# A change to a kernel

A Trainium2 kernel in Tile. Each change is traced through the code before it is run; then its result is given, and at the end why.

## The inputs

From the reference program:

~~~python
D_MODEL = 1024
BATCH = 1
SEQ = 512
DEPTH = 2
GRID_W = 64
CTX_LEN = 256
Q_BLOCK = 128
EPS = 1e-6
ROPE_BASE = 10000.0
H_A = 8
Q_LORA = 384
KV_LORA = 256
NOPE_A = 64
ROPE_A = 32
V_A = 64
H_B = 4
DH_B = 64
V_B = 2 * DH_B
D_FF = 2816
CONV_W = 3
QKV_B = H_B * 2 * DH_B
IN_W = Q_LORA + KV_LORA + ROPE_A + 3 * QKV_B + 2 * D_MODEL
N_EVEN = (DEPTH + 1) // 2
N_ODD = DEPTH // 2
POOL_WINDOWS = (2, 4, 8, 16)
POOL_GROUPS = 4
POOL_WIDTH = D_MODEL // 2
POOL_GDIM = POOL_WIDTH // POOL_GROUPS
SGU_GROUPS = 4
SGU_WIDTH = D_MODEL // 2
SGU_GDIM = SGU_WIDTH // SGU_GROUPS
SGU_CHUNK = 128
EVEN_IN = POOL_WIDTH + 2 * SGU_WIDTH
EVEN_MIX = POOL_WIDTH + SGU_WIDTH
NSA_HEADS = 8
NSA_KV_GROUPS = 2
NSA_HPG = NSA_HEADS // NSA_KV_GROUPS
NSA_HEAD_DIM = 64
NSA_WIDTH = NSA_HEADS * NSA_HEAD_DIM
NSA_KV_WIDTH = NSA_KV_GROUPS * NSA_HEAD_DIM
CMP_BLOCK = 32
CMP_STRIDE = 16
CMP_HIDDEN = 128
SEL_BLOCK = 64
SEL_TOPK = 16
WINDOW = 512
FORCE_SCORE = 1.0e4
ROPE_THETA = 500000.0
def setup_inputs(seed=0):
    out = dict(first_inputs(seed))
    for name, value in second_inputs(seed + 1).items():
        if name != "x":
            out[name + "_2"] = value
    return out
def setup_inputs(seed=0):
    import zlib
    import numpy as np
    out = dict(_drawn_inputs(seed))
    spreads = {}
    factors = {'g_mix': 8.0,
     'g_ffn': 3.745,
     'g_q': 8.0,
     'g_kv': 8.0,
     'lam_q1': 7.201,
     'lam_k1': 8.0,
     'lam_q2': 6.692,
     'lam_k2': 7.873,
     'g_sub': 8.0,
     'conv_b': 8.0,
     'ev_sgu_ln_b_2': 6.504,
     'od_cmp_k_pos_2': 8.0}
    for name, (base, spread) in spreads.items():
        noise = np.random.default_rng([zlib.crc32(name.encode()), seed]).standard_normal(out[name].shape)
        drawn = base * np.exp(spread * noise) if base else spread * noise
        out[name] = __import__('jax').numpy.asarray(drawn.astype(out[name].dtype))
    for name, factor in factors.items():
        out[name] = (out[name] * factor).astype(out[name].dtype)
    return out
~~~

## The kernel

This version passes the check below. Parts that the changes do not touch are left out, as marked.

~~~python
import contextlib
import itertools
import math
import numpy as np
import concourse.bass as bass
import concourse.tile as tile
from concourse import mybir
F32 = mybir.dt.float32
F32R = mybir.dt.float32r
I32 = mybir.dt.int32
BF16 = mybir.dt.bfloat16
AF = mybir.ActivationFunctionType
# ... lines 13 to 28 left out
COLS = {}
# ... lines 30 to 226 left out
class Build:
    def __init__(self, nc, tc, io, stop=None):
        self.nc, self.tc, self.io, self.stop = nc, tc, io, stop
    def col(self, name, j=0, n=1):
        c0, _ = COLS[name]
# ... lines 232 to 236 left out
        raw = self.wp.tile([128, 1024], F32, name="wraw", tag="raw", bufs=self.nw[0])
# ... lines 238 to 243 left out
            hi = self.wp.tile([128, 1024], F32R, name="whi", tag="whi", bufs=self.nw[1])
# ... lines 245 to 250 left out
        return self.tc.high_priority(offset=n) if n else contextlib.nullcontext()
    def split(self, dst, src, rows=slice(0, 128), c=slice(None), scale=None, srows=None):
# ... lines 253 to 261 left out
    def mm(self, out, w, x, wcols, xcols, first, last, wrows=slice(0, 128), xrows=slice(0, 128)):
        nc = self.nc
        for i, (a, b) in enumerate(((0, 0), (0, 1), (1, 0))):
            nc.tensor.matmul(out, w[a][wrows, wcols], x[b][xrows, xcols], start=first and i == 0,
                             stop=last and i == 2)
# ... lines 267 to 295 left out
    def psJ(self):
        return self.pp.tile([128, 1024], F32, name="psJ", tag="J", bufs=self.banks[0])
    def psM(self):
        return self.pp.tile([128, 512], F32, name="psM", tag="M", bufs=self.banks[1])
    @contextlib.contextmanager
    def psum(self, *banks):
        with self.tc.tile_pool(name="pp", bufs=1, space=PSUM) as pp:
# ... lines 303 to 338 left out
        for _ in g:
            pass
    def beside(self, main, side):
        for _ in main:
# ... lines 343 to 353 left out
    def finish(self, units, K, ks, segs, take, chain, pace, nxt=(), end=None):
        nxt = iter(nxt)
        for c in segs:
            side = iter(()) if c is segs[0] else chain(segs[0])
            for i, (m, w, w0) in enumerate(units):
# ... lines 359 to 363 left out
                if c is segs[0] and i % self.W["nxt"] == 0:
                    for ap in itertools.islice(nxt, 1):
                        self.ahead.append(self.weights(ap, spare=True))
            self.run_all(side)
        self.tail = itertools.chain(chain(segs[1]), end() if end else ())
# ... lines 369 to 371 left out
    def square(self, st, x, c, last, scale=1.0):
        nc = self.nc
        if st["acc"] is None:
            if self.joint:
                st["acc"], st["last"] = self.t3(), self.t3()
            else:
                both = self.p4.tile([128, 2, T], F32, name="stat", tag="u4", bufs=self.n4)
                st["acc"], st["last"] = both[:, 0], both[:, 1]
# ... lines 380 to 385 left out
    def sums(self, st, c):
        ps = self.psM()
        n = (c.stop - c.start) // 128
        for t in range(n):
            tc = slice(c.start + t * 128, c.start + t * 128 + 128)
            for i, x in enumerate((st["acc"], st["last"])):
                self.nc.tensor.matmul(ps[:, t:t + 1], x[:, tc], self.ones, start=i == 0, stop=i == 1)
        return ps[:, :n], n
    def spread(self, r, n):
        row = self.psM()
        self.rowcast(row, r, n)
        return row[:, :n * 128]
    def ada(self, l, order, conds, slot):
        nc = self.nc
        for i, j in enumerate(order):
# ... lines 401 to 405 left out
    def ada_block(self, l, j, cnd, raw, pool=False):
        nc = self.nc
        m = self.mod[cnd][l][:, j:j + 1]
        if pool:
            nc.gpsimd.tensor_mul(raw, raw, self.silu[cnd])
            nc.scalar.activation(raw, raw, AF.Copy, scale=0.5, accum_out=m)
# ... lines 412 to 414 left out
    def step(self, n=1):
        for _ in range(n):
# ... lines 417 to 422 left out
    def silus(self, conds=(0, 1)):
        new = lambda: self.p4.tile([128, 1024], F32, name="silu", tag="p4", bufs=self.n4)
# ... lines 425 to 427 left out
    def silu_row(self, cnd):
        nc, c = self.nc, self.silu[cnd]
        nc.sync.dma_start(c, self.io["cvec"][cnd:cnd + 1, :].to_broadcast([128, 1024]))
        nc.scalar.activation(self.junk, c, AF.Tanh, scale=0.5)
        nc.vector.scalar_tensor_tensor(c, self.junk, 1.0, c, op0=ALU.add, op1=ALU.mult)
    def rstd_cols(self, X, c, n):
# ... lines 434 to 440 left out
        ps = self.psM()
        for t in range(n // 128):
            tc = slice(t * 128, t * 128 + 128)
            for i, x in enumerate((acc, s)):
                nc.tensor.matmul(ps[:, t:t + 1], x[:, tc], self.ones, start=i == 0, stop=i == 1)
        return self.rsqrt(ps[:, :n // 128], n // 128, 1.0 / D, EPS)
    def lin(self, ps, w, H, n, nk=KD, w0=0, wm=128, rows=128):
# ... lines 448 to 456 left out
    def gates(self, l, H, n, pre, out, apart=0):
# ... lines 458 to 462 left out
        def part(i, j, pieces, get):
            t = self.t3()
            def done(c0, c1, ps):
                nc.scalar.activation(t[:, c0:c1], ps, AF.Tanh, scale=0.5)
                if len(out) == j:
                    out.append(self.dp.tile([128, TJ], F32, name="gate", tag="gate", bufs=2 * KD))
# ... lines 469 to 481 left out
        for i, (j, pieces) in enumerate(jobs):
            yield from part(i, j, pieces, pre[i][0][0][0] if i < len(pre) else None)
    def values(self, get, nk, H, heads):
        nc = self.nc
        V = [self.p6.tile([128, 6, heads, 2, 128 // heads], F32R, name="V", tag="u6", bufs=self.n6) for _ in range(4)]
        p = self.psJ()
        outs = [self.psM() for _ in range(4)] + [p[:, :512], p[:, 512:]]
        for k in range(nk):
# ... lines 490 to 493 left out
            for t in range(6):
                self.mm(outs[t], x, w, slice(t * 128, t * 128 + 128), wc, k == 0, k == nk - 1)
                if t % 3 == 2:
                    yield
        for t in range(6):
            for h in range(4):
                src = outs[t][:, h * 128:h * 128 + 128].rearrange("p (a b) -> p a b", a=heads)
                nc.scalar.activation(V[h][:, t, :, 0], src, AF.Copy)
                nc.vector.tensor_sub(V[h][:, t, :, 1], src, V[h][:, t, :, 0].bitcast(F32))
            yield
        return V
    def project(self, w, H, n, done, nk=KD, w0=0, pieces=((0, T), (T, TJ))):
        for c0, c1 in pieces:
            if c0 >= n:
                continue
            ps = self.psM()
            for k in range(nk):
                wc = slice(w0 + k * 128, w0 + k * 128 + 128)
                self.mm(ps[:, :c1 - c0], w, self.parts(H[k]), wc, slice(c0, c1), k == 0, k == nk - 1)
                yield
            done(c0, c1, ps[:, :c1 - c0])
    def spill(self, t, n):
        d = self.dp.tile([128, TJ], F32, name="heads", tag="heads", bufs=8)
        self.nc.gpsimd.dma_start(d[:, :n], t[:, :n])
        return d
    def turns(self, P):
        nc = self.nc
        ready = None
        for kt in range(7):
            now = None
            if kt < 6:
                ps = self.psM()
                for t in range(4):
                    nc.tensor.transpose(ps[:, t * 128:t * 128 + 128], P[t][:, kt * 128:kt * 128 + 128], self.ident)
                now = self.p4.tile([128, 2, 512], F32R, name="pt", tag="p4", bufs=self.n4)
                self.split(now, ps)
            yield kt - 1, ready
            ready = now
    def turn_ctx(self, P):
        nc = self.nc
        ps = self.psM()
        for kt in range(2):
            for t in range(2):
                nc.tensor.transpose(ps[:, kt * 256 + t * 128:kt * 256 + t * 128 + 128],
                                    P[:, t * 256 + kt * 128:t * 256 + kt * 128 + 128], self.ident)
        pt = self.p4.tile([128, 2, 512], F32R, name="pt", tag="p4", bufs=self.n4)
        self.split(pt, ps)
        return pt
    def b_setup(self, nq):
        nc = self.nc
        self.qb = [self.u6() for _ in range(2)]
# ... lines 545 to 547 left out
        self.b = [{} for _ in range(H_B)]
    def b_roped(self, w, H, n):
        nc = self.nc
        t, s = self.t3(), self.t3()
        def done(c0, c1, ps):
            if c0:
                nc.scalar.activation(t[:, c0:c1], ps, AF.Copy)
# ... lines 555 to 561 left out
    def b_project(self, l, h, H, nq):
# ... lines 563 to 567 left out
        for half, r in ((0, lo), (1, up)):
            nc.scalar.activation(qa[lo, half, :nq], t[r, :nq], AF.Copy)
            nc.scalar.activation(qa[up, half, :nq], t[r, :nq], AF.Copy)
            nc.vector.tensor_sub(qb[r, half, :nq], t[r, :nq], qa[r, half, :nq].bitcast(F32))
# ... lines 572 to 575 left out
        for half, r, o in ((0, lo, up), (1, up, lo)):
            nc.scalar.activation(k[r, half], t[r], AF.Copy)
            nc.vector.tensor_sub(k[o, half], t[r], k[r, half].bitcast(F32))
        self.b[h].update(qa=qa, qb=qb, k=k)
        yield
    def b_score(self, ps, h, half, qs, keys):
        b = self.b[h]
        for i, q in enumerate((b["qa"], b["qb"])):
            for c0, c1 in keys:
                self.nc.tensor.matmul(ps[:, c0 - keys[0][0]:c1 - keys[0][0]], q[:, half, qs:qs + 128],
                                      b["k"][:, half, c0:c1], start=i == 0, stop=i == 1)
    def b_scores(self, l, h, nq):
# ... lines 588 to 600 left out
        for t in range(4):
            c = self.small()
            P = [self.t3() for _ in range(2)]
            for i in range(2):
                S = self.psJ()
# ... lines 606 to 614 left out
        if nq > T:
            Pc = [self.t3() for _ in range(2)]
            for t in range(2):
                S = self.psJ().rearrange("p (a b) -> p a b", a=2)
# ... lines 619 to 632 left out
    def b_values(self, l, h, V, nq):
# ... lines 634 to 636 left out
        o = self.psM()
        for kt, pt in self.turns(b["P"]):
            if pt is not None:
                self.mm(o, (V[:, kt, 0, 0], V[:, kt, 0, 1]), self.parts(pt), slice(0, 128), slice(0, T), kt == 0, kt == 5)
            yield
        nc.scalar.activation(ob[:, :T], o, AF.Copy)
        nc.scalar.activation(sq[:, :T], o, AF.Square)
        if nq > T:
            o = self.psM()
            pt = self.turn_ctx(b["Pc"])
            for kt in range(2):
                self.mm(o[:, :TC], (V[:, 4 + kt, 0, 0], V[:, 4 + kt, 0, 1]), self.parts(pt), slice(0, 128),
                        slice(kt * 256, kt * 256 + 256), kt == 0, kt == 1)
            nc.scalar.activation(ob[:, T:], o[:, :TC], AF.Copy)
# ... lines 651 to 653 left out
    def b_norm(self, l, h, nq):
# ... lines 655 to 658 left out
        ps = self.psM()
# ... lines 660 to 667 left out
        for c0, c1 in ((0, T), (T, TJ)):
            if c0 < nq:
                row = self.psM()
# ... lines 671 to 677 left out
    def a_inputs(self, l, H, nq):
        nc = self.nc
        raw, acc2 = [], self.t3()
# ... lines 681 to 692 left out
        def done(c0, c1, ps):
            if c0:
                nc.scalar.activation(kr[64:96, c0:c1], ps[64:96], AF.Copy)
# ... lines 696 to 700 left out
        ps = self.psM()
# ... lines 702 to 705 left out
        row = self.psJ()
# ... lines 707 to 714 left out
        kb = [self.u6() for _ in range(4)]
# ... lines 716 to 720 left out
        ps = self.psM()
# ... lines 722 to 757 left out
    def a_score(self, ps, h, qs, keys):
        q, k = self.a["q"][h], self.a["kb"][h % 4]
        for i, (x, y) in enumerate(((0, 0), (0, 1), (1, 0))):
# ... lines 761 to 763 left out
    def a_scores(self, h, nq):
        nc, a = self.nc, self.a
        a["P"][h] = []
        for t in range(4):
            S = self.psJ()
# ... lines 769 to 779 left out
        if nq > T:
            S = self.psJ().rearrange("p (a b) -> p a b", a=2)
# ... lines 782 to 796 left out
    def a_values(self, h, V, nq):
# ... lines 798 to 804 left out
        def done(o, c0, c1):
            nc.scalar.activation(s[:64, c0:c1], o[64:128, :c1 - c0], AF.Copy)
            nc.vector.tensor_add(oa[r, c0:c1], o[0:64, :c1 - c0], s[:64, c0:c1])
        o = self.psM()
        for kt, pt in self.turns(a["P"][h]):
            for b in range(2 if pt is not None else 0):
                nc.tensor.matmul(o, V[:, kt, i], pt[:, b], start=kt == 0 and b == 0, stop=kt == 5 and b == 1)
            yield
        done(o, 0, T)
        if nq > T:
            o = self.psM()
            pt = self.turn_ctx(a["Pc"][h])
            for kt in range(2):
                for b in range(2):
                    nc.tensor.matmul(o[:, :TC], V[:, 4 + kt, i], pt[:, b, kt * 256:kt * 256 + 256],
                                     start=kt == 0 and b == 0, stop=kt == 1 and b == 1)
# ... lines 821 to 825 left out
    def weave(*gens):
        live = [[0, i, *g] for i, g in enumerate(gens)]
        got = [None] * len(gens)
        while live:
            x = min(live, key=lambda x: x[4][0] + (x[4][1] - x[4][0]) * (x[0] + 0.5) / x[3] if len(x) > 4 else (x[0] + 0.5) / x[3])
            try:
                next(x[2])
                x[0] += 1
            except StopIteration as e:
                got[x[1]] = e.value
                live.remove(x)
        return got
    @staticmethod
    def part(gen, n):
        yield from itertools.islice(gen, n)
    def attention(self, l, H, nq, gates, per):
        io, weave = self.io, self.weave
        self.phase = 1
        V = weave((self.values(lambda k2: self.weights(io["w_in"][l, 16 + k2]), KD, H, 1), 20))[0]
        self.b_setup(nq)
        weave((self.b_project(l, 0, H, nq), 34))
        W = self.W
        ns, nv = (11, 8) if nq > T else (9, 7)
        for h in range(H_B):
# ... lines 850 to 861 left out
            weave(*[x for x in todo if x[1]])
        weave((self.b_values(l, H_B - 1, V[H_B - 1], nq), nv, W["bw"]), (inputs, n - W["ai"]),
# ... lines 864 to 866 left out
        weave((self.a_project(l, 0, nq), 16), (self.b_norm(l, H_B - 1, nq), 2, W["bn"]))
        V = weave((self.values(lambda k2: self.weights(io["w_va"][l]), 2, self.a["ckv"], 2), 10))[0]
        ns, nv = (5, 8) if nq > T else (4, 8)
        for h in range(H_A):
# ... lines 871 to 875 left out
            weave(*todo)
        OB = [b["o"] for b in self.b]
        merge_b = weave((self.merge_b(l, OB, nq), 5), (self.a_values(H_A - 1, V[3], nq), nv))[0]
# ... lines 879 to 882 left out
    def fetch_heads(self, src, n):
        out = []
        for d in src:
# ... lines 886 to 891 left out
    def merge_b(self, l, OB, n):
        ob = self.fetch_heads(OB, n)
        w = [self.weights(self.io["w_br"][l, m]) for m in range(2)]
        if n > T:
            pb = [self.out(n) for _ in range(2)]
        else:
            j = self.psJ()
            pb = [[(j[:, i * T:i * T + T], 0, T)] for i in range(2)]
        yield
        yield from self.prods([(pb[i], w[i], 512) for i in range(2)], ob, [slice(0, n)], range(4))
        return ob, w, pb
    def merge(self, l, OA, G, n, ob, w2, pb2, xsrc, segs, chain, nxt):
# ... lines 904 to 919 left out
        pa2 = [self.out(n, True) for _ in range(2)]
# ... lines 921 to 954 left out
        self.finish([(m, unit(m), 0) for m in range(5, KD)], M, range(KD), segs, take, chain(X, st), 4, nxt)
        return X
    def mod_chain(self, l, X, st, gain, sc, sh, H):
        nc = self.nc
        def chain(c):
            if not H:
                H.extend(self.uu() for _ in range(KD))
            mod = self.mod[c.start >= T][l]
            ps, n = self.sums(st, c)
            r = self.rsqrt(ps, n, 1.0 / D, EPS)
            a = self.small()
            nc.vector.scalar_tensor_tensor(a, mod[:, sc * 8:sc * 8 + 8], 1.0, self.col(f"{gain}{l}", 0, 8), op0=ALU.add,
                                           op1=ALU.mult)
            yield
            yield
            row = self.spread(r, n)
            for m in range(KD):
                t, u = self.tt(), H[m]
                nc.vector.scalar_tensor_tensor(t[:, c], X[m][:, c], a[:, m:m + 1], row, op0=ALU.mult, op1=ALU.mult)
                shc = mod[:, sh * 8 + m:sh * 8 + m + 1]
                nc.scalar.activation(u[:, 0, c], t[:, c], AF.Identity, bias=shc)
                nc.vector.scalar_tensor_tensor(u[:, 1, c], t[:, c], shc, u[:, 0, c].bitcast(F32), op0=ALU.add,
                                               op1=ALU.subtract)
                yield
        return chain
    def conv_ffn(self, l, H, X, n, segs, segs2, take, chain, nxt, end=None):
# ... lines 981 to 997 left out
        for k0, nk in BLOCKS:
            hid = []
            for j in range(k0, k0 + nk):
                ts = []
                for half in range(2):
                    if first:
                        pieces = first.pop(0)[0]
                    else:
                        w = self.weights(io["w_up"][l, 2 * j + half])
                        self.step(2)
                        pieces = self.out(n, half)
                        self.run_all(self.prods([(pieces, w, 0)], H, full))
                    ts.append(conv(j + half * NFF, pieces))
                ta, tb = ts
# ... lines 1012 to 1031 left out
        self.finish(self.halves(io["w_down"][l], unit), hid, range(4), segs2, take, chain, 2, nxt, end)
    def halves(self, src, unit):
        w = [self.weights(src[unit + i], spare=i == 3) for i in range(4)]
        return [(2 * i + h, w[i], 512 * h) for i in range(4) for h in range(2)]
    def lambdas(self):
        nc = self.nc
        self.nlam, self.gsub = [], []
        for l in range(L):
            t = self.t3()
            nc.sync.dma_start(t[:, :256], self.io["lam"][l:l + 1].rearrange("o a b -> o (a b)").to_broadcast([128, 256]))
# ... lines 1042 to 1051 left out
    def first_block(self):
# ... lines 1053 to 1055 left out
        X = [self.t3() for _ in range(KD)]
        for m in range(KD):
            nc.sync.dma_start(X[m][:, :T], io["xT"][m])
        def raw():
            return self.wp.tile([128, 1024], F32, name="araw", tag="raw", bufs=self.nw[0])
        def raw6():
            return self.p6.tile([128, 2 * TJ], F32, name="araw", tag="u6", bufs=self.n6)[:, :1024]
        def sixths(*which):
            return [s * 8 + j for s in which for j in range(8)]
        H = [self.u6() for _ in range(KD)]
# ... lines 1066 to 1078 left out
        def stats(cnd):
# ... lines 1080 to 1082 left out
            row = self.psM()
# ... lines 1084 to 1113 left out
        pre = [([(self.psM(), 0, T)], self.weights(io["w_in"][0, i]), 0) for i in range(3)]
# ... lines 1115 to 1119 left out
        for _ in self.prods(pre, H, [slice(0, T)]):
            next(ahead, None)
        lat, ctx, A, B = slice(0, T), slice(T, TJ), slice(0, TC), slice(TC, T)
        for l in range(L):
# ... lines 1124 to 1126 left out
            else:
                xs = []
                for m in range(KD):
                    d = self.dp.tile([128, T], F32, name="xs", tag="xs", bufs=KD)
                    nc.gpsimd.dma_start(d, X[m][:, :T])
                    xs.append(d)
                pre = self.first_units([io["w_in"][l, i] for i in range(3)], [[(self.psM(), 0, T)] for _ in range(3)])
                self.start(pre, H, [lat])
            G, done, per = [], self.W["g"][l][0], 16 if n > T else 8
            if l == 0:
                gates = self.gates(l, H, n, pre, G, self.W["ap0"])
                lone = self.W["ap0"] - 3
                self.weave((self.part(gates, 3 + 8 * lone), 8 * lone), (lead(KD), 8))
# ... lines 1140 to 1144 left out
            self.weave((self.part(gates, done), done), (self.side_steps(), 33))
# ... lines 1146 to 1164 left out
            if l == 0:
                self.silus()
                self.side = itertools.chain(self.ada(1, sixths(1, 0), (0, 1), raw),
# ... lines 1168 to 1180 left out
            else:
# ... lines 1182 to 1186 left out
                self.conv_ffn(l, H, X, n, segs, [A, B], take, S["chain"], [io["ev_in"][i] for i in range(5)])
# ... lines 1188 to 1191 left out
    def t2(self):
        return self.p2.tile([128, T], F32, name="t2", tag="t2", bufs=self.n2)
    def u4(self):
        return self.p4.tile([128, 2, T], F32R, name="u4", tag="u4", bufs=self.n4)
    def ps(self):
        return self.pp.tile([128, T], F32, name="ps", tag="ps", bufs=8)
    def state(self):
        return {"H": [self.u4() for _ in range(KD)], "row": self.t2(),
                "rc": self.sm.tile([128, 4], F32, name="rc", tag="rc", bufs=2)}
    def entry(self, X):
        nc = self.nc
        S, st, st2 = self.state(), self.stat(), self.stat()
# ... lines 1204 to 1208 left out
        def chain(c):
            ps, n = self.sums(st, c)
            r = self.rsqrt(ps, n, 1.0 / D, EPS)
            ps, n = self.sums(st2, c)
            v, r2 = self.small(), self.small()
            nc.vector.tensor_mul(v[:, :n], r, r)
            nc.vector.tensor_mul(v[:, :n], v[:, :n], ps)
            self.rsqrt(v[:, :n], n, 1.0 / D, EPS, r2[:, :n])
            t0 = c.start // 128
            nc.vector.tensor_mul(rc[:, t0:t0 + n], r2[:, :n], r)
            yield
            yield
            nc.scalar.activation(S["row"][:, c], self.spread(rc[:, t0:t0 + n], n), AF.Copy)
            row = self.spread(r, n)
            for m in range(KD):
                nc.vector.scalar_tensor_tensor(X[m][:, c], X[m][:, c], self.col("g_final", m), row, op0=ALU.mult,
                                               op1=ALU.mult)
                yield
        S["take"], S["chain"] = take, chain
        return S
    def border(self, X, M, st, post, pre):
        nc = self.nc
        S = self.state() if pre else {}
        stx = self.stat() if pre else None
        def chain(c):
            ps, n = self.sums(st, c)
            r = self.rsqrt(ps, n, 1.0 / D, EPS)
            yield
            yield
            row = self.spread(r, n)
            for m in range(KD):
                nc.vector.scalar_tensor_tensor(M[m][:, c], M[m][:, c], self.col(post, m), row, op0=ALU.mult, op1=ALU.mult)
                nc.vector.tensor_add(X[m][:, c], X[m][:, c], M[m][:, c])
                if pre:
                    self.split(S["H"][m], X[m][:, c], c=c, scale=self.col(pre, m))
                    self.square(stx, X[m][:, c], c, m == KD - 1)
                elif not self.stop:
                    nc.sync.dma_start(self.io["out"][m][:, c], X[m][:, c])
                yield
        def end():
# ... lines 1249 to 1252 left out
            nc.scalar.activation(S["row"], self.spread(S["rc"], n), AF.Copy)
        S["chain"], S["end"] = chain, end if pre else None
# ... lines 1255 to 1258 left out
        ps = self.bank() if ps is None else ps
        self.run_all(self.prods([([(ps, 0, T)], w, w0)], K, self.ALL, range(nk)))
        return ps
    def wide2(self, get, H, n, outs, per=2):
        for k in range(KD):
# ... lines 1264 to 1267 left out
            for t in range(4):
                self.mm(outs[t][:, :n], x, w, slice(t * 128, t * 128 + 128), wc, k == 0, k == KD - 1)
            yield
    def out_proj(self, name, Y, X, post, pre, nxt, order=range(KD), first=None):
# ... lines 1272 to 1274 left out
        def take(m, ps, c, last):
            if m not in M:
                M[m] = self.t2()
            nc.scalar.activation(M[m][:, c], ps, AF.Copy)
# ... lines 1279 to 1291 left out
        S = self.border(X, M, st, post, pre)
        self.finish([(m, w[m], 0) for m in range(4, KD)], Y, range(KD), self.HALVES, take, S["chain"], 3, nxt, S["end"])
        return S
    def gelu2(self, t, src):
        nc = self.nc
        s = self.t2()
        n = src.shape[-1]
        s, t = s[:src.shape[0], :n], t
        c = math.sqrt(2.0 / math.pi)
        nc.scalar.activation(s, src, AF.Square)
        nc.vector.scalar_tensor_tensor(s, s, 1 / 0.044715, src, op0=ALU.add, op1=ALU.mult)
        nc.scalar.activation(s, s, AF.Tanh, scale=0.044715 * c)
        nc.vector.scalar_tensor_tensor(t, s, 1.0, src, op0=ALU.add, op1=ALU.mult)
    def swiglu(self, l, S, X, post, pre, nxt, beside=iter(())):
# ... lines 1306 to 1308 left out
        M, st = [self.t2() for _ in range(KD)], self.stat()
# ... lines 1310 to 1315 left out
        for k0, nk in BLOCKS:
            hid = []
            for j in range(k0, k0 + nk):
# ... lines 1319 to 1321 left out
                s, g = self.t2(), self.t2()
# ... lines 1323 to 1327 left out
                u = self.u4()
# ... lines 1329 to 1332 left out
            for m0 in range(0, 0 if tail else KD, step):
                w = self.weights(io["ffn_dn"][l, unit])
                unit += 1
                outs = [self.bank() for _ in range(step)]
                self.run_all(self.prods([([(ps, 0, T)], w, i * nk * 128) for i, ps in enumerate(outs)], hid, self.ALL,
                                        range(nk)))
                for i, ps in enumerate(outs):
                    if k0 == 0:
                        nc.scalar.activation(M[m0 + i], ps, AF.Copy)
# ... lines 1342 to 1344 left out
        S = self.border(X, M, st, post, pre)
        self.finish(self.halves(io["ffn_dn"][l], unit), hid, range(4), self.HALVES, take, S["chain"], 2, nxt, S["end"])
        return S
    def even_mixer(self, S, X, post, pre, nxt):
# ... lines 1349 to 1353 left out
        consts = self.p4.tile([128, 2, T], F32, name="sgu", tag="u4", bufs=self.n4)
        bias, wraw = consts[:, 0], consts[:, 1]
        pinv, tril = self.t2(), self.t2()
# ... lines 1357 to 1359 left out
        nc.sync.dma_start(bias, io["sgu_bias"].rearrange("g t -> (g t)").unsqueeze(0).to_broadcast([128, 512]))
        Z = []
        for pieces, _, _ in first:
            z = self.t2()
# ... lines 1364 to 1366 left out
        def pool(gi):
            win = POOL_W[gi]
            cur, s = Z[gi], 1
            while s < win:
                b = self.t2()
                nc.vector.tensor_add(b[:, s:], cur[:, s:], cur[:, :T - s])
                nc.scalar.activation(b[:, :s], cur[:, :s], AF.Copy)
                cur, s = b, 2 * s
                yield
            d = self.t2()
# ... lines 1377 to 1379 left out
            u = self.u4()
# ... lines 1381 to 1383 left out
        def spatial():
            for gi in range(4):
                nc.gpsimd.tensor_mul(wraw[:, gi * 128:gi * 128 + 128], wraw[:, gi * 128:gi * 128 + 128], tril[:, :128])
            ws = self.u4()
            self.split(ws, wraw)
            ps = self.psM()
# ... lines 1390 to 1397 left out
        def gated(z):
            t = self.t2()
            self.gelu2(t, z)
            return t
        def values(t):
            z, g = self.t2(), self.t2()
            nc.scalar.activation(z, pv[t], AF.Identity, scale=rc[:, t:t + 1])
            self.gelu2(g, z)
            st, c = self.small(), self.small()
            bn = self.sm.tile([128, 6], F32, name="bn", tag="bn", bufs=4)
# ... lines 1408 to 1413 left out
            v = self.u4()
            self.split(v, g)
            V.append(v)
        pools = itertools.chain.from_iterable(pool(gi) for gi in range(4))
        js = [self.psJ() for _ in range(2)]
        pv = [js[t // 2][:, (t % 2) * T:(t % 2) * T + T] for t in range(4)]
        ws = None
        for k, _ in enumerate(self.wide2(lambda k: self.weights(io["ev_in"][8 + k]), H, 512, pv)):
            for _ in range(2):
# ... lines 1423 to 1428 left out
        for j in range(1, 4):
            w = self.weights(io["ev_in"][4 + j])
            values(j - 1)
            zu[j - 1] = self.unit2(w, H, ps=self.psM())
# ... lines 1433 to 1435 left out
        js = [self.psJ() for _ in range(2)]
        po = [js[t // 2][:, (t % 2) * T:(t % 2) * T + T] for t in range(4)]
        for gi in range(4):
            self.mm(po[gi], wpool, self.parts(pooled[gi]), slice(gi * 128, gi * 128 + 128), slice(0, T), True, True)
        for gi in range(4):
            if gi:
                z = self.t2()
                nc.vector.tensor_mul(z, zu[gi - 1], row)
                U[gi] = gated(z)
            y = self.u4()
            self.split(y, po[gi], scale=self.col("pool_scale", gi))
            Y.append(y)
        for gi in range(4):
            ps = self.bank()
            gc = slice(gi * 128, gi * 128 + 128)
            for t in range(4):
                self.mm(ps[:, t * 128:t * 128 + 128], self.parts(V[t]), self.parts(ws), gc, gc, True, True)
            m = self.t2()
            b = bias[:, gc].unsqueeze(1).to_broadcast([128, 4, 128])
# ... lines 1455 to 1457 left out
            y = self.u4()
# ... lines 1459 to 1461 left out
    def rope_tables(self):
# ... lines 1463 to 1468 left out
        for kind in "nr":
            tab = self.p4.tile([128, 2, T], F32, name="rope", tag="u4", bufs=self.n4)
            ang = self.t2()
            nc.sync.dma_start(ang.bitcast(I32), self.io["pos"].to_broadcast([128, T]))
# ... lines 1473 to 1475 left out
            for i, quarter in ((0, 0.25), (1, 0.0)):
                n, r = self.t2(), tab[:, i]
# ... lines 1478 to 1489 left out
                nc.scalar.activation(r, r, AF.Sin)
                yield
            nc.gpsimd.tensor_scalar(tab[:, 1], tab[:, 1], self.col(f"sgn_{kind}"), 1.0, op0=ALU.mult, op1=ALU.mult)
            self.tables[kind] = tab
    def rope2(self, ps, cos, sin, mask):
        nc = self.nc
        t, s = self.t2(), self.t2()
        nc.vector.stream_shuffle(s, ps, mask)
        nc.vector.tensor_mul(t, ps, cos)
        nc.gpsimd.tensor_mul(s, s, sin)
        nc.gpsimd.tensor_add(t, t, s)
        return t
    def compress(self, which, src):
        nc, io = self.nc, self.io
        a = self.p4.tile([128, 1024], F32, name="cmpin", tag="u4", bufs=self.n4)
        S = a[:, :528].rearrange("p (g m) -> p g m", g=2)
        nc.vector.memset(a[:, 248:264], 0.0)
        nc.vector.memset(a[:, 264 + 248:528], 0.0)
        for g in range(2):
            for par in range(2):
# ... lines 1510 to 1536 stand in the diff
        yield
        return u
    def nsa_keys(self, t):
        nc = self.nc
        K = [self.u4() for _ in range(2)]
        for g, k in enumerate(K):
            r, o = slice(g * 64, g * 64 + 64), slice(64 - g * 64, 128 - g * 64)
            nc.scalar.activation(k[r, 0], t[r], AF.Copy)
            nc.scalar.activation(k[o, 0], t[r], AF.Copy)
            nc.vector.tensor_sub(k[r, 1], t[r], k[r, 0].bitcast(F32))
            nc.vector.tensor_sub(k[o, 1], t[r], k[r, 0].bitcast(F32))
        return K
    def nsa_inputs(self, S):
        nc, io = self.nc, self.io
        H, row, rc = S["H"], S["row"], S["rc"]
        cos, sin = self.tables["n"][:, 0], self.tables["n"][:, 1]
        mask = [(i + 8) % 16 if i < 16 else i for i in range(32)]
        a = self.a = {}
        yield from self.prods_units(
            [lambda ps: a.update(kw=self.nsa_keys(self.rope2(ps, cos, sin, mask)))], [io["od_in"][3]], H)
        def vv(k):
            return self.weights(io["od_vv"][:, k * 840:min(k * 840 + 840, 2240)], 840 if k < 2 else 560)
        js = [self.psJ() for _ in range(2)]
        pv = [js[t // 2][:, (t % 2) * T:(t % 2) * T + T] for t in range(4)]
        yield from self.wide2(vv, H, 280, pv, per=3)
        rch = self.small()
        nc.vector.tensor_scalar(rch[:, :4], rc, 0.5, None, op0=ALU.mult)
        V = a["V"] = [self.p4.tile([128, 4, 2, 2, 64], F32R, name="V", tag="u4", bufs=self.n4) for _ in range(2)]
        gate = a["gate"] = self.gate
        for t in range(4):
            sc = rc[:, t:t + 1]
            for br in range(2):
                src = pv[t][:, br * 128:br * 128 + 128].rearrange("p (g d) -> p g d", g=2)
                nc.scalar.activation(V[br][:, t, :, 0], src, AF.Identity, scale=sc)
                nc.vector.scalar_tensor_tensor(V[br][:, t, :, 1], src, sc, V[br][:, t, :, 0].bitcast(F32), op0=ALU.mult,
                                               op1=ALU.subtract)
            nc.scalar.activation(gate[:, :, :, t], pv[t][:, 256:280].rearrange("p (h c) -> p h c", c=3), AF.Tanh,
                                 scale=rch[:, t:t + 1])
        nc.vector.tensor_scalar(gate, gate, 0.5, 0.5, op0=ALU.mult, op1=ALU.add)
        nc.vector.tensor_mul(gate[:, :, 0, :], gate[:, :, 0, :], self.cmp_valid.unsqueeze(1).to_broadcast([128, 8, 4]))
        yield
        a["Q"] = [None] * 8
        for j in range(4):
            def query(ps):
                t = self.rope2(ps, cos, sin, mask)
                q = self.u4()
                for g in range(2):
                    r, o = slice(g * 64, g * 64 + 64), slice(64 - g * 64, 128 - g * 64)
                    nc.scalar.activation(q[r, g], t[r], AF.Copy)
                    nc.vector.tensor_sub(q[o, g], t[r], q[r, g].bitcast(F32))
                    a["Q"][g * 4 + j] = q[:, g]
            yield from self.prods_units([query], [io["od_in"][4 + j]], H)
    def prods_units(self, done, src, H):
        for f, ap in zip(done, src):
            w = self.weights(ap)
            ps = self.psM()
# ... lines 1593 to 1595 left out
    def nsa_blocks(self, kt, vt):
        nc, io = self.nc, self.io
        kc = yield from self.compress(0, kt)
        vc = yield from self.compress(1, vt)
        w2 = self.weights(io["cmp_w2"], 192)
        ps = self.psM()
        self.mm(ps[:, :64], w2, self.parts(kc), slice(0, 128), slice(0, 64), True, True)
        self.split(self.kc, ps[:, :64])
        yield
        self.vz = []
        zz = self.p4.tile([128, 2, 4, 128], F32R, name="vz", tag="u4", bufs=self.n4)
        nc.vector.memset(zz.bitcast(F32), 0.0)
        for g in range(2):
            rep = self.u4()
            for part in range(2):
                nc.vector.tensor_copy(rep[:, part, :128].rearrange("p (a n) -> p a n", a=4),
                                      vc[:, part, g * 32:g * 32 + 32].bitcast(F32).unsqueeze(1).to_broadcast([128, 4, 32]))
            ps = self.psM()
            self.mm(ps[:, :64], self.parts(rep), w2, slice(0, 128), slice(128, 192), True, True)
            z = zz[:, g]
            for i in range(4):
                r = slice(i * 32, i * 32 + 32)
                nc.scalar.activation(z[r, i, :64], ps[r, :64], AF.Copy)
                nc.vector.tensor_sub(z[r, i, 64:], ps[r, :64], z[r, i, :64].bitcast(F32))
            self.vz.append(z)
# ... lines 1621 to 1639 stand in the diff
        nc.vector.tensor_sub(v16, v16, c[:, 0].unsqueeze(2).to_broadcast([128, 16, 32]))
        nc.scalar.activation(s, s, AF.Exp, scale=64 ** -0.5)
        nc.vector.reduce_sum(c[:, 1], v16, axis=AX.X)
        nc.vector.reciprocal(c[:, 2], c[:, 1])
        nc.vector.tensor_mul(c[:, 3].rearrange("p (t h) -> p t h", t=4),
                             c[:, 2].rearrange("p (t h) -> p t h", t=4),
                             a["gate"][:, g * 4:g * 4 + 4, 0, :].rearrange("p h t -> p t h"))
        nc.vector.tensor_mul(v16, v16, c[:, 3].unsqueeze(2).to_broadcast([128, 16, 32]))
        yield
        pt = self.psM()
        for t in range(4):
            nc.tensor.transpose(pt[:, t * 128:t * 128 + 128], s[:, t * 128:t * 128 + 128], self.ident)
        u = self.u4()
        self.split(u, pt)
        a.setdefault("PC", {})[g] = u
        yield
    def nsa_scores(self, h):
        nc, a = self.nc, self.a
        g = h // 4
        scale = 64 ** -0.5
        full = [self.t2() for _ in range(5)]
# ... lines 1661 to 1664 left out
        for t in range(4):
            n = 128 * (t + 1)
            w = max(n, 256)
            S = self.psJ().rearrange("p (a b) -> p a b", a=2)
            for br, k in enumerate((a["ks"][g], a["kw"][g])):
# ... lines 1670 to 1684 left out
    def nsa_values(self, h, done):
        nc, a = self.nc, self.a
        g, j = h // 4, h % 4
        if g == 0:
            a["y"] = self.t2()
        y, P = a["y"], a["P", h]
        o = self.psM()
        for b in range(2):
            nc.tensor.matmul(o, self.vz[g][:, j], a["PC"][g][:, b], start=b == 0, stop=False)
        tiles = [(br, kt, min(kt * 128, 256)) for br in range(2) for kt in range(4)]
        ready = None
        for x in tiles + [None]:
            now = None
            if x:
                br, kt, q0 = x
                pt = self.psM()
                for t in range(kt, 4):
                    nc.tensor.transpose(pt[:, t * 128:t * 128 + 128], P[br, t][:, kt * 128:kt * 128 + 128], self.ident)
                now = self.u4()
                if q0 < kt * 128:
                    nc.gpsimd.memset(now[:, :, q0:kt * 128].bitcast(F32), 0.0)
                self.split(now, pt[:, kt * 128:], c=slice(kt * 128, T))
            if ready:
                (br, kt, q0), u = ready
                for b in range(2):
                    nc.tensor.matmul(o[:, q0:], a["V"][br][:, kt, g], u[:, b, q0:], start=False, stop=not x and b == 1)
            ready = x, now
            yield
        s = self.t2()
        nc.scalar.activation(s[:64], o[64:], AF.Copy)
# ... lines 1715 to 1718 left out
    def ret_values(self, S):
        H, rc = S["H"], S["rc"]
        js = [self.psJ() for _ in range(2)]
        pv = [js[t // 2][:, (t % 2) * T:(t % 2) * T + T] for t in range(4)]
        yield from self.wide2(lambda k: self.weights(self.io["od_in"][20 + k]), H, 512, pv)
        self.rv = []
        for t in range(4):
            v = self.u4()
            self.split(v, pv[t], scale=rc[:, t:t + 1])
            self.rv.append(v)
        yield
    def ret_project(self, h, S):
# ... lines 1731 to 1733 left out
        mask = [(i + 16) % 32 for i in range(32)]
        r = self.r[h] = {"qk": []}
        def qk(ps):
            u = self.u4()
            self.split(u, self.rope2(ps, cos, sin, mask))
            r["qk"].append(u)
        def gate(ps):
            z, sg = self.t2(), self.t2()
# ... lines 1742 to 1746 left out
    def ret_attend(self, h, done):
# ... lines 1748 to 1750 left out
        dec = self.t2()
        nc.sync.dma_start(dec, io["decay"][h])
        o = self.psM()
        ready = None
        for j in range(5):
            if j < 4:
                n, q0 = T - 128 * j, min(128 * j, 256)
                ps = self.psM()
                self.mm(ps[:, q0:], self.parts(k), self.parts(q), slice(j * 128, j * 128 + 128), slice(q0, T), True, True)
                yield
                t = self.t2()
                nc.vector.tensor_mul(t[:, :n], ps[:, 128 * j:], dec[:, :n])
                now = self.u4()
# ... lines 1764 to 1766 left out
            if j:
                u, q1 = ready
                self.mm(o[:, q1:], self.parts(self.rv[j - 1]), self.parts(u), slice(h * 128, h * 128 + 128), slice(q1, T),
# ... lines 1770 to 1772 left out
        of = self.t2()
        nc.scalar.activation(of, o, AF.Copy)
        mean = self.psM()
        nc.tensor.matmul(mean, self.avg, of, start=True, stop=True)
        yield
        nc.vector.tensor_sub(of, of, mean)
        sq = self.t2()
        nc.scalar.activation(sq, of, AF.Square)
        yield
        c = self.psM()
# ... lines 1783 to 1788 left out
        done(4 + h, of)
        yield
    def odd_mixer(self, S, X, post, pre, nxt):
        nc, io, weave = self.nc, self.io, self.weave
        H, row = S["H"], S["row"]
        self.phase = 8
        first = self.first_units([io["od_in"][i] for i in range(3)], [[(self.psM(), 0, T)] for _ in range(3)])
        self.start(first, H, self.HALVES)
        first = [x[0][0][0] for x in first]
        xd = []
        for m in range(KD):
            d = self.dp.tile([128, T], F32, name="xd", tag="xd", bufs=KD)
            nc.gpsimd.dma_start(d, X[m])
            xd.append(d)
        for kind in "nr":
            for i in range(2):
                nc.vector.tensor_mul(self.tables[kind][:, i], self.tables[kind][:, i], row)
        cos, sin = self.tables["n"][:, 0], self.tables["n"][:, 1]
        mask = [(i + 8) % 16 if i < 16 else i for i in range(32)]
        kt = self.rope2(first[0], cos, sin, mask)
# ... lines 1809 to 1815 stand in the diff
        def keep(i, t):
            if i == 3:
                spilled[i] = t
                return
            spilled[i] = self.dp.tile([128, T], F32, name="yd", tag="yd", bufs=8)
            nc.gpsimd.dma_start(spilled[i], t)
        weave((self.ret_values(S), 9), (self.nsa_compressed(0), 6), (self.nsa_compressed(1), 6))
        self.r = {}
        self.phase = 9
        chain = itertools.chain.from_iterable
        projects = chain(self.ret_project(i, S) for i in range(H_B))
        attends = chain(self.ret_attend(i, keep) for i in range(H_B))
        order = [g * 4 + j for j in range(4) for g in range(2)]
        W = self.W
        self.run_all(self.part(projects, W["rp"][0]))
        for i, h in enumerate(order):
            todo = [(self.nsa_scores(h), 4, W["ns"])]
            if i:
                todo.append((self.nsa_values(order[i - 1], keep), 10, W["nv"]))
            for g, n, w in ((attends, W["ra"][i], W["raw"]), (projects, W["rp"][1 + i], W["rpw"])):
                if n:
                    todo.append((self.part(g, n), n, w))
            weave(*todo)
        self.run_all(projects)
        self.run_all(attends)
        X = [self.t2() for _ in range(KD)]
        K = [None] * KD
        def fetch(i):
            t = self.t2()
            nc.sync.dma_start(t, spilled[i])
            K[i] = self.u4()
# ... lines 1847 to 1851 left out
        weave((self.prods([([(ps, 0, T)], w, 0) for ps, w in units], K, self.ALL, (4, 5, 6, 7, 0, 1, 2), True, False), 7),
              (self.nsa_values(order[-1], keep), 10))
        K[3] = self.u4()
# ... lines 1855 to 1860 left out
        S = self.even_mixer(S, X, "ln_mix_post0", "ln_ffn_pre0", [io["ffn_gu"][0, i] for i in range(3)])
        if self.stop == "mix0":
            return X
        S = self.swiglu(0, S, X, "ln_ffn_post0", "ln_mix_pre1", [io["od_in"][i] for i in range(3)], self.rope_tables())
        if self.stop == "ffn0":
            return X
        X, S = self.odd_mixer(S, X, "ln_mix_post1", "ln_ffn_pre1", [io["ffn_gu"][1, i] for i in range(3)])
# ... lines 1868 to 1871 left out
    def second_pools(self):
# ... lines 1873 to 1875 left out
        self.n2, self.n4 = 22, 30
        new = lambda name: self.second.enter_context(tc.tile_pool(name=name, bufs=1))
        self.p2, self.p4, self.cp2 = new("q2"), new("q4"), new("qc")
        for n, shape in (("cmp_mask", [128, 128]), ("cmp_valid", [128, 4]), ("cmp_pos", [128, 32])):
# ... lines 1880 to 1884 left out
        self.kc = self.cp2.tile([128, 2, 64], F32R, name="kc")
        self.gate = self.cp2.tile([128, 8, 3, 4], F32, name="gate")
        causal = self.t2()[:, :128]
# ... lines 1888 to 1891 left out
    def consts(self):
        nc, io = self.nc, self.io
        def load(name, shape, src=None, dt=F32):
            t = self.cp.tile(shape, dt, name=f"c_{name}")
            nc.sync.dma_start(t, io[name] if src is None else src)
# ... lines 1897 to 1907 left out
    def run(self):
        nc, tc, io = self.nc, self.tc, self.io
        with tc.tile_pool(name="cp", bufs=1) as cp, tc.tile_pool(name="sm", bufs=1) as sm, \
                tc.tile_pool(name="dp", bufs=1, space=DRAM) as dp, \
                tc.tile_pool(name="wp", bufs=1) as wp:
            self.cp, self.sm, self.dp, self.wp = cp, sm, dp, wp
            self.consts()
            self.n3, self.n4, self.n6 = 12, 4, 18
            self.nw = 3, 3
            self.joint, self.bank_i, self.side, self.tail, self.ahead = True, -1, None, iter(()), []
            with self.psum(2, 4), contextlib.ExitStack() as self.first, contextlib.ExitStack() as self.second:
                new = lambda name: self.first.enter_context(tc.tile_pool(name=name, bufs=1))
                self.p3, self.p4, self.p6, rp = new("p3"), new("p4"), new("p6"), new("rp")
# ... lines 1921 to 1946 left out
~~~

## The check

Each version is built for the chip and then run in the instruction-level simulator with its race detector on. The run must end, and the outputs must be finite and agree with the reference within bounds. A version can fail by a data race, a semaphore race, a deadlock, NaN or inf, wrong values, a read of memory that it has not written, or a refusal by the build. The simulator fills memory that was never written with NaN and refuses most reads of bytes that still belong to an earlier tile. Tile gives a tile its slot at its first write; tiles of one tag take their slots in the order in which the code first writes them, while other ready work may be reordered; a deadlock over slots is found when the kernel is built.

## Change 1, to the kernel above

~~~diff
--- before.py
+++ after.py
@@ -1510,27 +1510,32 @@
                 s = src[g * 64:g * 64 + 64, :].rearrange("p (m r) -> p m r", r=2)[:, :, par]
                 nc.vector.tensor_copy(S[par * 64:par * 64 + 64, g, :256], s)
             yield
-        x = [self.p4.tile([128, 16, 2, 32], t, name=f"cmpx{i}", tag="u4", bufs=self.n4)
-             for i, t in enumerate((F32, F32R, F32R))]
+        x0 = self.p4.tile([128, 16, 2, 32], F32, name="cmpx", tag="u4", bufs=self.n4)
+        x = [self.p4.tile([128, 8, 2, 64], F32R, name="cmpp", tag="u4", bufs=self.n4) for _ in range(2)]
         pos = self.cmp_pos[:, which * 16:which * 16 + 16]
         for g in range(2):
             src4 = bass.AP(tensor=S.tensor, offset=S[:, g, :].offset, ap=[S.ap[0], [1, 16], [8, 32]])
-            nc.vector.tensor_add(x[0][:, :, g, :], src4, pos.unsqueeze(2).to_broadcast([128, 16, 32]))
-            yield
-        nc.scalar.activation(x[1], x[0], AF.Copy)
-        nc.vector.tensor_sub(x[2], x[0], x[1].bitcast(F32))
+            nc.vector.tensor_add(x0[:, :, g, :], src4, pos.unsqueeze(2).to_broadcast([128, 16, 32]))
+            yield
+        for half in range(2):
+            src = x0[:, half * 8:half * 8 + 8].rearrange("p r g n -> p r (g n)")
+            nc.scalar.activation(x[half][:, :, 0], src, AF.Copy)
+            nc.vector.tensor_sub(x[half][:, :, 1], src, x[half][:, :, 0].bitcast(F32))
         yield
         ps = self.psM()
         for half in range(2):
             w = self.weights(io["cmp_w1"][2 * which + half])
             for p in range(8):
-                pr = half * 8 + p
-                xx = (x[1][:, pr].rearrange("p g n -> p (g n)"), x[2][:, pr].rearrange("p g n -> p (g n)"))
-                self.mm(ps[:, :64], w, xx, slice(p * 128, p * 128 + 128), slice(0, 64), pr == 0, pr == 15)
-                if p % 4 == 3:
+                both = x[half][:, p].rearrange("p a n -> p (a n)")
+                for i in range(2):
+                    nc.tensor.matmul(ps[:, :128], w[i][:, p * 128:p * 128 + 128], both, start=half + p + i == 0,
+                                     stop=half == 1 and p == 7 and i == 1)
+                if p % 2:
                     yield
         t = self.t2()
-        self.gelu2(t[:, :64], ps[:, :64])
+        nc.scalar.activation(t[:, 64:128], ps[:, 64:128], AF.Copy)
+        nc.vector.tensor_add(t[:, 64:128], t[:, 64:128], ps[:, :64])
+        self.gelu2(t[:, :64], t[:, 64:128])
         yield
         u = self.u4()
         self.split(u, t[:, :64], c=slice(0, 64), scale=0.5)
@@ -1621,19 +1626,19 @@
             yield
     def nsa_compressed(self, g):
         nc, a = self.nc, self.a
-        ps = self.psM()
-        pv4 = ps.rearrange("p (t h n) -> p t h n", t=4, h=4)
+        ps = self.psJ()
+        pv = ps.rearrange("p (t h b n) -> p t h b n", t=4, h=4, b=2)
         for j in range(4):
             q = a["Q"][g * 4 + j]
             for t in range(4):
-                for b in range(2):
-                    nc.tensor.matmul(pv4[:, t, j, :], q[:, t * 128:t * 128 + 128], self.kc[:, b, g * 32:g * 32 + 32],
-                                     start=b == 0, stop=b == 1)
-            yield
-        s = self.t2()
-        s4 = s.rearrange("p (t h n) -> p t h n", t=4, h=4)
-        for j in range(4):
-            nc.vector.tensor_add(s4[:, :, j, :], pv4[:, :, j, :], self.cmp_mask.rearrange("p (t n) -> p t n", t=4))
+                nc.tensor.matmul(pv[:, t, j], q[:, t * 128:t * 128 + 128], self.kc[:, :, g * 32:g * 32 + 32], start=True,
+                                 stop=True)
+            yield
+        s, s1 = self.t2(), self.t2()
+        v = lambda x: x.rearrange("p (t h n) -> p t h n", t=4, h=4)
+        mask = self.cmp_mask.rearrange("p (t n) -> p t n", t=4).unsqueeze(2).to_broadcast([128, 4, 4, 32])
+        nc.vector.tensor_add(v(s1), pv[:, :, :, 0], mask)
+        nc.vector.tensor_add(v(s), pv[:, :, :, 1], v(s1))
         c = self.cp2.tile([128, 4, 16], F32, name="cmpc", tag="cmpc", bufs=2)
         v16 = s.rearrange("p (x n) -> p x n", n=32)
         nc.vector.reduce_max(c[:, 0], v16, axis=AX.X)
@@ -1809,7 +1814,7 @@
         vt = self.t2()
         nc.vector.tensor_mul(vt, first[1], row)
         ks = self.nsa_keys(self.rope2(first[2], cos, sin, mask))
-        weave((self.nsa_inputs(S), 54), (self.nsa_blocks(kt, vt), 27))
+        weave((self.nsa_inputs(S), 54), (self.nsa_blocks(kt, vt), 33))
         self.a["ks"] = ks
         del first, kt, vt
         spilled = {}
~~~

### Trace

1. The hunks in order.
- `compress`: one F32 tile `x0` and two F32R tiles `[128, 8, 2, 64]` (tag `u4`) replace the three `cmpx` tiles. High and low parts sit side by side. The matmuls write `ps[:, :128]` (tag `M`) as one group of 32, and a Copy and an add fold the two column halves in `t`.
- `nsa_compressed`: `psM` becomes `psJ` (tag `J`, two banks). Sixteen single matmuls of 64 columns replace 32 of 32 columns. A new `t2` tile `s1` and two 4-D adds appear.
- `odd_mixer`: the weave count of `nsa_blocks` goes from 27 to 33.

2. Shapes in `compress`. `x0` holds 16·2·32 = 1024 fp32, 4096 bytes per partition. Each `x[half]` holds 8·2·64 = 1024 elements, the size of `u4()`. The number of `u4` tiles stays three. `x0[:, half*8:half*8+8]` merged over `(g n)` is `[128, 8, 64]`, which matches `x[half][:, :, 0]`. The `tensor_add` loop writes both `g` halves of `x0` before the split reads them. The Copy writes part 0 and the `tensor_sub` writes part 1, so all 128 columns of `both` are written. Both SBUF inputs of the sub start at partition 0.

3. Does the accumulation cover the old sum? First trip, half 0, p 0, i 0: `start=half + p + i == 0` is true. It writes 128 columns, 512 bytes of one bank, and sets their bits. Trip i 1 adds `w[1]` against the same `both`. A middle trip (half 1, p 0, i 0) has sum 1, so it accumulates. The last trip (half 1, p 7, i 1) carries `stop`. Row `pr = half*8 + p` of the old code is `x[half][:, p]`, with the same weight columns `p*128:p*128+128`. Columns 0:64 end as Σ(w_hi+w_lo)·x_hi and columns 64:128 as Σ(w_hi+w_lo)·x_lo. Their sum is the three old terms plus the small lo·lo term.

4. The fold. `activation(t[:, 64:128], ps[:, 64:128], AF.Copy)` runs on ScalarE. The add on VectorE reads `t[:, 64:128]` and `ps[:, :64]`, one PSUM input only. Can the two engines meet in the bank? The add reads what the Copy writes, so Tile holds it until the Copy completes. `gelu2` then reads `t[:, 64:128]` from SBUF, takes `n = 64`, and writes `t[:, :64]`, a disjoint range that `split` reads next.

5. The weave count. The old `compress` yields 2+2+1+4+1+1 = 11 times. The old `nsa_blocks` yields 22+1+2 = 25, plus the closing call 26, against a constant of 27. The new `compress` yields 15, giving 33. The mismatch is harmless to completion: `while live` runs each generator to `StopIteration`, and the count only enters the ordering key.

6. Does the new order move a read before its write? `nsa_inputs` touches `H`, `rc`, the tables and `self.a`. `nsa_blocks` touches `kt`, `vt`, `self.kc` and `self.vz`. They share no data, and both end before `nsa_compressed` is started. On tag `M` (4 slots), each generator holds one open tile in the printed lines, so two of four are live. The `raw`/`whi` rings have 3 slots. `compress` holds one weight across 4 yields instead of 2, while `nsa_inputs` holds one. With keys (x+0.5)/33 against (y+0.5)/54, four steps of `compress` span about 6.5 steps of `nsa_inputs`; the old two steps at 27 spanned 4. The body of `weights` and the yields of `prods_units` are left out, so the ring cannot be run fully.

7. Banks in `nsa_compressed`. `pv` is `[128, 4, 4, 2, 32]`, and `pv[:, t, j]` starts at column t·256 + j·64. For t 0, j 0 it covers 0:64; for t 1, j 3, 448:512; for t 2, j 0, 512:576; for t 3, j 3, 960:1024. No output crosses the bank edge at 512. Every matmul has `start=True, stop=True`, so nothing accumulates. The Trainium skill, "PSUM — Partial Sum Buffer", states that such a matmul clears bits and leaves other data readable. The moving operand `self.kc[:, :, g*32:g*32+32]` is `[128, 2, 32]`, written whole by `self.split(self.kc, ps[:, :64])`. The two adds give q·kc_hi + mask + q·kc_lo, the old value, each with one PSUM input and three free dims.

8. Tag `J` slots. `self.psum(2, 4)` gives `J` two slots and `M` four: 2·2 + 4 = 8 banks. The weave `(ret_values, 9), (nsa_compressed(0), 6), (nsa_compressed(1), 6)` now asks for four `J` tiles: `js[0]`, `js[1]`, and one `ps` per group. Can two slots serve them? Keys are (x+0.5)/9 = 0.056, 0.167, 0.278, 0.389, 0.5, 0.611, 0.722, 0.833, 0.944 and (x+0.5)/6 = 0.083, 0.25, 0.417, 0.583, 0.75, 0.917.

9. The order by hand. At 0.056, `ret_values` runs k 0 of `wide2`. Its loop `for t in range(4): self.mm(outs[t]...)` ends before the `yield`, so `js[0]` (t 0, 1) and `js[1]` (t 2, 3) are both first written and both slots are taken. At 0.083, group 0 writes `pv[:, t, 0]`, the third `J` tile; group 1 follows with the fourth. The `js` tiles are released only after k 7 (key 0.833) and the splits into `self.rv` (key 0.944). Lines 1264 to 1267 of `wide2` are left out.

10. Program order alone would stall TensorE at 0.083, but ready work may be reordered, so the k 1 to 7 matmuls can pass the blocked ones. Is there a cycle through another tag? Group 0's fifth step (0.75) writes `s1` and `s` (tag `t2`). Its sixth step (0.917) does `pt = self.psM()`, then `u = self.u4()` and `self.split(u, pt)`; group 1 does the same at 0.917. The last step of `ret_values` (0.944) does `v = self.u4()` and `self.split(v, pv[t], ...)`. All are tag `u4`, and the code writes both `u` tiles before the first `v`.

11. The chain. Tiles of one tag are first written in code order, so `v` for t 0 waits on `u` of group 0. That `u` needs `pt`, which needs `s`, which needs `s1`, which reads the third `J` tile. That tile needs a slot, freed only when `js[0]` is released. `js[0]` is released after its readers, the splits into `v` for t 0 and 1. The chain returns to its start, however many `u4` slots are free. In the old code `ps` came from `M`, whose four slots held two `ps` and two `pt`, and `u` never depended on `js`.

12. Weighing. Steps 2 to 5 and 7 close on shapes, flags, banks and values. Step 6 leaves the weight ring partly open on unseen lines, a possibility only, and it would also be a slot deadlock. Steps 9 to 11 give a cycle between the `J` slots and the `u4` write order, fixed by the weave keys and independent of schedule. The build should find it before any simulation, so the forecast is a deadlock.

Verdict before the run: it deadlocks (chance of passing: 7 in 100).

### Result

The version deadlocked.

~~~text
DeadlockException: Deadlock detected!
Tile psJ_23735 (needed by I-23736, InstMatmult from kernel.py::1634) is waiting for a slot of tag 'J' of pool 'pp' (bufs=2); all of that tag's slots are held by psJ_23715, psJ_23716.
Tile whi_24041 (needed by I-24043, InstActivation from kernel.py::247) is waiting for a slot of tag 'whi' (without tag= or offset=, a tile's tag is its name) of pool 'wp' (bufs=3); all of that tag's slots are held by whi_23925, whi_23965, whi_24005.
Tile wraw_24439 (needed by I-24440, InstDMACopy from kernel.py::238) is waiting for a slot of tag 'raw' of pool 'wp' (bufs=3); all of that tag's slots are held by wraw_24039, wraw_24157, wraw_24304.
If the tiles on a line above must be live at the same time, raise bufs= for their tag or give some of them another tag.
  line 1947, in kernel: with tile.TileContext(nc) as tc:
~~~

## Trying a fix

Steps 8 to 11 found it: `psJ_23735` is a group's `ps` in `nsa_compressed`; `psJ_23715` and `psJ_23716` are the `js` of `ret_values`. The weave call set the cycle. The `whi` and `raw` lines are likely its backlog. Both groups must finish with `J` before `js` is written.

~~~diff
--- before.py
+++ after.py
@@ -1825,5 +1825,6 @@
             spilled[i] = self.dp.tile([128, T], F32, name="yd", tag="yd", bufs=8)
             nc.gpsimd.dma_start(spilled[i], t)
-        weave((self.ret_values(S), 9), (self.nsa_compressed(0), 6), (self.nsa_compressed(1), 6))
+        weave((self.nsa_compressed(0), 6), (self.nsa_compressed(1), 6))
+        weave((self.ret_values(S), 9))
         self.r = {}
         self.phase = 9
~~~

The two `ps` tiles now take the `J` slots after `nsa_inputs`, and the adds into `s1` and `s` free them without needing anything from `ret_values`. Its `js` tiles come next, and every `v` follows both `u` in code order with `js` already placed. Peak `J` demand is two, the `u4` total is unchanged, and `s1` adds two `t2` tiles against 22 slots. The risks left are left-out lines and a value or race fault that the deadlock hid. Chance of passing: 87 in 100.

The patched version passed the check.

The pass confirms that running the groups' scores before `js` removes the deadlock; the patched version was not run on a chip. It cures the fault and gives up the weave with `ret_values`. "The weave call set the cycle" is only half of the cause: the call fixes the order that closes the cycle, but that line was unchanged, and `ps = self.psJ()` set it off. "must" is too strong, since two `psM()` tiles per group are another place, unproven here. The backlog reading guesses at left-out lines.

## Why change 1 failed

The deciding rule comes from the check: tiles of one tag are first written in code order, so a tile can wait for an earlier tile of its tag even when slots are free. The message prints no `u4` line; that closing edge comes from the code. Before the change, `ps = self.psM()` kept these scores off `J`, so the unchanged weave was safe.

On a chip. The build stops while the instructions are being ordered, so no program exists and nothing reaches a chip.

The trace in hindsight. Steps 8 and 9 decided it, and the message bears out that both `J` slots were held. Step 11 closed the cycle through `u4`, an edge that the message does not print; the patched version, which puts the groups first, passes as that cycle predicts but does not isolate the edge. Its "freed only when `js[0]` is released" is too narrow: `js[1]` would serve as well, but its readers also write `v` tiles that come after `u`, so the cycle stands. Steps 6 and 9 rested on left-out lines of `weights`, `prods_units` and `wide2`. The doubt of step 6 on the weight rings is settled for that weave: the patched version keeps the new `compress` and the count 33.

To carry over. When a change moves a tile to another tag inside a woven generator, count the tiles of that tag live across all generators of the weave against its `bufs`. Then check whether the holders' release depends, directly or through the first-write order of another tag, on the tile that waits.
